# A change to a kernel

A Trainium2 kernel in raw Bass. Each change is traced through the code before it is run; then its result is given, and at the end why.

## The inputs

From the reference program:

~~~python
D_MODEL = 1024
BATCH = 1
SEQ = 2048
DEPTH = 1
DEC_BATCH = 8
DEC_SEQ = 1
PAST_LEN = 8192
PAGE_SIZE = 128
HEAD_DIM = 64
D_MIX = D_MODEL
A_HEADS = (D_MIX // 2) // HEAD_DIM
A_KV_HEADS = 1
B_HEADS = (D_MIX - A_HEADS * HEAD_DIM) // HEAD_DIM
B_KV_HEADS = 2
IDX_HEADS = 8
IDX_DIM = 64
TOPK_MAX = 256
ROPE_DIM = HEAD_DIM // 4
IDX_ROPE_DIM = IDX_DIM // 4
ROPE_THETA = 500000.0
N_META = 16
D_FF = ((8 * D_MODEL + 3 * 256 - 1) // (3 * 256)) * 256
Q_BLOCK = 128
LN_EPS = 1e-5
ALPHA = (2.0 * DEPTH) ** 0.25
BETA = (8.0 * DEPTH) ** -0.25
FORGET_BIAS_INIT = 3.0
FORGET_W_SCALE = 0.5
IN_SIZES = (A_HEADS * HEAD_DIM, A_KV_HEADS * HEAD_DIM, A_KV_HEADS * HEAD_DIM,
            IDX_HEADS * IDX_DIM, IDX_DIM, IDX_HEADS,
            B_HEADS * HEAD_DIM, B_KV_HEADS * HEAD_DIM, B_KV_HEADS * HEAD_DIM, B_HEADS)
N_IN = sum(IN_SIZES)
kernel_name = 'hybrid_dsa_fox_decode_step'
~~~

The reference program's inputs, by name, type and shape:

~~~text
x_prompt: float32 [1, 2048, 1024]
x_sample: float32 [8, 1, 1024]
cache_a_kv: float32 [1, 640, 128, 2, 1, 64]
cache_idx_k: float32 [1, 640, 128, 64]
cache_b_kv: float32 [1, 640, 128, 2, 2, 64]
cache_b_logf: float32 [1, 640, 128, 8]
page_table: int32 [8, 64]
meta: float32 [16, 1024]
ln_emb_g: float32 [1024]
ln_emb_b: float32 [1024]
w_in: float32 [1, 1024, 2000]
b_forget: float32 [1, 8]
w_o: float32 [1, 1024, 1024]
ln1_g: float32 [1, 1024]
ln1_b: float32 [1, 1024]
w_gate: float32 [1, 1024, 2816]
w_up: float32 [1, 1024, 2816]
w_down: float32 [1, 2816, 1024]
ln2_g: float32 [1, 1024]
ln2_b: float32 [1, 1024]
~~~

## The kernel

This version passes the check below. Parts that the changes do not touch are left out, as marked.

~~~python
from contextlib import ExitStack
import numpy as np
import concourse.bass as bass
from concourse import mybir
F32 = mybir.dt.float32
F32R = mybir.dt.float32r
I32 = mybir.dt.int32
ALU = mybir.AluOpType
ACT = mybir.ActivationFunctionType
AX = mybir.AxisListType
ds = bass.ds
P = 128
D = 1024
KD = D // P
N_META, SEQ, N_SAMPLE = 16, 2048, 8
TOTAL = N_META + SEQ
ALL = TOTAL + N_SAMPLE
TILES = -(-ALL // P)
ROWS = TILES * P
HD = 64
HEADS = 8
PAST, PAGE = 8192, 128
PAGES = PAST // PAGE
TOPK = 256
ROPE = 16
# ... lines 26 to 35 left out
def wait_alone(eng, semaphore, value):
    eng.wait_ge(semaphore, value)
# ... lines 38 to 41 left out
        self.eng, self.sem, self.n, self.base = eng, sem, 0, 0
# ... lines 43 to 45 left out
    def wait(self):
        self.eng.wait_ge(self.sem, self.base + self.n)
# ... lines 48 to 64 left out
def project(nc, X, RT, W_IN, LN_G, LN_B, BF, CONST, PN, QTA, QTB, KTD, HN, keep):
    ident, ones = keep["ident"], keep["ones"]
    with ExitStack() as ctx:
        def sb(name, shape, dt=F32):
            return ctx.enter_context(nc.sbuf_tensor(name, shape, dt))
        def sem(name):
            return ctx.enter_context(nc.semaphore(name))
# ... lines 72 to 145 left out
        block = ctx.enter_context(nc.Block())
        @block.sync
        def _(sp):
# ... lines 149 to 154 left out
            def load(t, p, i):
# ... lines 156 to 158 left out
                sp.dma_start(x_in[p][:], X[ds(t * P, P), :]).then_inc(x_here[p], 16)
                sp.dma_start(rt[p][:], RT[ds(t * P, P), :]).then_inc(x_here[p], 16)
# ... lines 161 to 165 left out
        def _(pool):
# ... lines 167 to 173 left out
            def stage(t, p, i):
                wait_alone(pool, h_done, t + 1)
                pool.dma_start(HN[ds(t * P, P), :], x_in[p][:]).then_inc(h_stored[p], 16)
                wait_alone(pool, lf_done, t + 1)
                pool.dma_start(PN[ds(t * P, P), :], pn[p][:]).then_inc(pn_stored[p], 16)
# ... lines 179 to 188 left out
            def store_q(t):
                wait_alone(pool, q_evac, 5 * (t + 1))
                pool.dma_start(QTA[ds(t * P, P), :], qaiT[:].rearrange("p a b c -> p (a b c)")).then_inc(q_stored, 16)
                pool.dma_start(QTB[ds(t * AUG, AUG), :], qbT[:].rearrange("p a b c -> p (a b c)")).then_inc(q_stored, 16)
                m, at = (N_META, 0) if is_first(t) else (P, t * P - (P - N_META))
                pool.dma_start(KTD[0:2, :, ds(at, m)].rearrange("a p n -> p a n"), kT[:, 0:2, 0:m]).then_inc(k_stored, 16)
                pool.dma_start(KTD[2:4, 0:AUG, ds(at, m)].rearrange("a p n -> p a n"), kT[0:AUG, 2:4, 0:m]).then_inc(k_stored, 16)
# ... lines 196 to 263 left out
        def _(act):
            def tile(t, p, i):
# ... lines 266 to 271 left out
                for j in range(PROJ_CHUNKS):
                    act.wait_ge(proj_ps, t * PROJ_CHUNKS + j + 1)
                    act.activation(pn[p][:, j * PROJ_W:(j + 1) * PROJ_W], pP[:, j, 0:PROJ_W], ACT.Copy).then_inc(pn_done, 1)
# ... lines 275 to 279 left out
                act.activation(sp_e[:], az[:], ACT.Exp, scale=-1.0).then_inc(act_own, 1)
# ... lines 281 to 285 left out
            def copy_h(t, p):
# ... lines 287 to 289 left out
                act.activation(hT[p][:].rearrange("p a b -> p (a b)"), pT[:].rearrange("p a b -> p (a b)"),
                               ACT.Copy).then_inc(hT_done, 1)
            def copy_q(t):
                if not is_first(t):
                    act.wait_ge(q_stored, 32 * t)
                for b in (0, 1, 3, 4):
# ... lines 296 to 299 left out
                    act.activation(out.rearrange("p a b -> p (a b)"), pQ[0:rows, b % 2, :], ACT.Copy).then_inc(q_evac, 1)
# ... lines 301 to 307 left out
        def _(v):
            ch = Chain(v, dve)
            def norm(t, p, turn):
                v.wait_ge(x_here[p], 32 * (turn + 1))
# ... lines 312 to 382 left out
BITS = 32
def count_at_least(v, out, x, cand, cnt):
    return v.tensor_scalar(out, x, cand.bitcast(F32), 0.0, ALU.is_ge, ALU.add, accum_out=cnt)
# ... lines 386 to 398 left out
    yield v.tensor_scalar(ties, x, least, 0.0, ALU.is_gt, ALU.add, accum_out=cnt)
# ... lines 400 to 406 left out
SPAN = 1024
TURNED = 4
class Tally:
    def __init__(self, first=0):
        self.n, self.base, self.outer = first, 0, []
    def at(self, more=0):
        return self.base + (self.n + more)
    def add(self, k=1):
        self.n += k
# ... lines 416 to 422 left out
def wait(eng, semaphore, value):
    if not isinstance(value, int) or value > 0:
        wait_alone(eng, semaphore, value)
def spans(width):
    parts = -(-width // SPAN)
    each = -(-width // (16 * parts)) * 16
    return [(c, min(each, width - c)) for c in range(0, width, each)]
QT = SEQ // P
def width(t):
    return (t + 1) * P + N_META
def attend(nc, PN, QTA, QTB, KTD, MASK, MT, keep):
    ident = keep["ident"]
    LATE = 32
    with ExitStack() as ctx:
        def sb(name, shape, dt=F32):
            return ctx.enter_context(nc.sbuf_tensor("at_" + name, shape, dt))
        def sem(name):
            return ctx.enter_context(nc.semaphore(name))
        ka_high = sb("ka_high", [P, TOTAL], F32R)
        ka_low = sb("ka_low", [P, TOTAL], F32R)
        ki_high = sb("ki_high", [P, TOTAL], F32R)
        ki_low = sb("ki_low", [P, TOTAL], F32R)
        kbT = sb("kbT", [P, 2, TOTAL])
        va = sb("va", [P, QT + 1, HD])
        vb = sb("vb", [P, QT + 1, 2 * HD])
        q_raw = sb("q_raw", [P, HEADS, P])
        q_a = sb("q_a", [P, HEADS, P], F32R)
        q_i = sb("q_i", [P, HEADS, P], F32R)
        qbT = sb("queries_b", [AUG, 2, 4, P])
        wi = [sb(f"wi{p}", [P, HEADS]) for p in range(2)]
        mask = sb("mask", [P, TOTAL])
        scores = [sb(f"scores{p}", [P, TOTAL]) for p in range(2)]
        cand = sb("cand", [P, 1], I32)
# ... lines 456 to 462 stand in the diff
        den = sb("den", [P, 2 * HEADS])
        rden = sb("rden", [P, 2 * HEADS])
        rsum = sb("rsum", [P, 2, P])
        mixT = sb("mixT", [P, 8, P])
        S = [ctx.enter_context(nc.psum_tensor(f"S{b}", [P, SPAN], F32)) for b in range(2)]
        tr = [ctx.enter_context(nc.psum_tensor(f"tr{b}", [P, 4, P], F32)) for b in range(2)]
        pv = [ctx.enter_context(nc.psum_tensor(f"pv{b}", [P, 2, P], F32)) for b in range(2)]
        kb_here = [sem(f"kb_here{part}") for part in range(2)]
        k_here = [sem(f"k_here{step}") for step in range(4)]
        k_split = sem("k_split")
        v_here = [sem(f"v_here{part}") for part in range(2)]
        raw_here = sem("raw_here")
        q_split = sem("q_split")
        qb_here = sem("qb_here")
        wi_here = sem("wi_here")
# ... lines 478 to 483 stand in the diff
        exp_done = sem("exp_done")
        tr_full = sem("tr_full")
        tr_copied = sem("tr_copied")
        pv_step = sem("pv_step")
        norm_step = sem("norm_step")
        rden_done = sem("rden_done")
        mix_stored = sem("mix_stored")
        COUNTS = ("full", "relu", "acc", "topk", "ttr", "exp", "tr", "pvs", "norm")
        FIRST_TOPK = TOPK // P - 1
# ... lines 493 to 495 left out
        def units(t):
            return len(spans(width(t)))
        def weighed(t, g):
            t, g = t + g // 4, g % 4
            return 4 * sum(range(2, t + 2)) + (g + 1) * (t + 2)
        def turned(t, g):
            return weighed(t, g) + max(0, 4 * t + g + 1)
        def has_next_scores(t):
# ... lines 504 to 513 stand in the diff
            return mask[:, TOTAL - width(t):TOTAL]
        def load_keys(queue, to, k, signal, first, last):
            rows = to.shape[0]
            queue.dma_start(to[:, first:last], KTD[k, 0:rows, first:last]).then_inc(signal, 16)
        block = ctx.enter_context(nc.Block())
        @block.sync
        def _(sp):
            def load_raw(t, a):
# ... lines 522 to 528 stand in the diff
            def load_wi(t, p):
                sp.dma_start(wi[p][:], PN[ds((t + 1) * P, P), WI:WI + HEADS]).then_inc(wi_here, 16)
            def store_mix(t):
# ... lines 532 to 559 stand in the diff
                    sp.dma_start(to[N_META:P, 0], PN[P:2 * P - N_META, c]).then_inc(v_here[0], 16)
                    sp.dma_start(to[:, 1], PN[2 * P - N_META:3 * P - N_META, c]).then_inc(v_here[0], 16)
            for t in range(QT):
                tile(t)
            wait(sp, norm_step, 4 * QT)
            store_mix(QT - 1)
            sp.wait_ge(mix_stored, 16 * QT)
        @block.gpsimd
        def _(pool):
            def split(q, turn):
                wait(pool, raw_here, turn * 64 + 64)
                pool.tensor_copy(q[:], q_raw[:]).then_inc(q_split, 1)
# ... lines 572 to 578 stand in the diff
                pool.tensor_copy(high[:, cols], low[:, cols].bitcast(F32)).then_inc(k_split, 1)
                pool.wait_ge(k_split, 2 * step + 1)
                pool.tensor_tensor(low[:, cols], low[:, cols].bitcast(F32), high[:, cols].bitcast(F32), ALU.subtract).then_inc(k_split, 1)
# ... lines 582 to 589 stand in the diff
                    pool.dma_start(to[0:N_META, QT], PN[P + SEQ - N_META:P + SEQ, c]).then_inc(v_here[1], 16)
            pool.dma_start(mask[:, 0:TOTAL - near], MASK[:, 0:TOTAL - near]).then_inc(mask_here[1], 16)
            for g in range(2):
# ... lines 593 to 619 stand in the diff
                        ins = pe.matmul(out[:, lo:lo + w], lhsT, rhs, start=(k == 0), stop=(k == len(passes) - 1))
# ... lines 621 to 627 stand in the diff
                                    for lo in range(0, w, 512)])
            def split_products(kind, q, high, low, W, n):
                for c, w in spans(W):
                    unit(kind, n, [(lo, min(512, w - lo), [(q, keys[:, c + lo:c + min(w, lo + 512)]) for keys in (high, low)])
                                   for lo in range(0, w, 512)])
            def turn(n, of):
                wait(pe, tr_copied, n["tr"].at(-state["ends"]))
                for h in range(4):
                    ins = pe.transpose(tr[state["tb"] % 2][:, h, :], of(h), ident[:])
                ins.then_inc(tr_full, 1)
                n["tr"].add()
                state["ends"] = 1
                state["tb"] += 1
            def turn_sums_and_late(n, slot, late):
                wait(pe, tr_copied, n["tr"].at(-1))
                for c in range(2):
                    for e in range(2):
                        h = slot + 2 * c + e
                        ins = pe.matmul(tr[state["tb"] % 2][e * HD:(e + 1) * HD, c, :], rden[:, h:h + 1].to_broadcast([P, HD]),
                                        ident[:], start=True, stop=True)
                ins.then_inc(tr_full, 1)
                for h in range(4):
                    ins = pe.matmul(tr[state["tb"] % 2][0:N_META, 2, h * LATE:(h + 1) * LATE], late(h), ident[:, P - LATE:P],
# ... lines 651 to 653 left out
                state["ends"] = 2
                state["tb"] += 1
            def weigh(blocks, W, n, values):
                nb = W // P
                grp, bank = state["group"] % 2, state["group"] % 2
                for two in pairs(blocks):
                    if two[0] == 0:
# ... lines 661 to 663 left out
                        if state["group"] == 0 or state["group"] == 4:
                            wait(pe, v_here[state["group"] // 4], 16 * (6, 4)[state["group"] // 4])
                    ready = state["turned"]
                    for kb in two:
                        turn(n, lambda h: probs[:, grp, h, kb * P:(kb + 1) * P])
                        state["turned"] = state["turned"] + [(kb, n["tr"].at(), state["block"] % TURNED)]
                        state["block"] += 1
                    over = two[-1] == nb - 1
                    if over:
                        wait(pe, rden_done, state["group"] + 1)
                        slot = 4 * (state["group"] % 4)
                        turn_sums_and_late(n, slot, lambda h: probs[:, grp, h, nb * P:nb * P + N_META])
                        ready = state["turned"]
                    for done, copied, at in ready:
                        wait(pe, tr_copied, copied)
                        turned_probs = pT[:, at, :].rearrange("p (c e n) -> p e c n", e=2, n=P)
                        for e in range(2):
                            ins = pe.matmul(pv[bank][e * HD:(e + 1) * HD], values(done, P), turned_probs[:, e],
                                            start=(done == 0), stop=False)
                        ins.then_inc(pv_step, 1)
                    state["turned"] = state["turned"][len(ready):]
                    if over:
                        wait(pe, tr_copied, n["tr"].at(-1))
                        late_probs = pT[0:N_META, state["block"] % TURNED, 0:4 * LATE].rearrange("p (c e n) -> p e c n", e=2, n=LATE)
                        for e in range(2):
                            ins = pe.matmul(pv[bank][e * HD:(e + 1) * HD, :, P - LATE:P], values(nb, N_META), late_probs[:, e],
                                            start=False, stop=True)
                        ins.then_inc(pv_step, 1)
                        state["block"] += 1
                        n["norm"].add(1)
# ... lines 694 to 705 stand in the diff
                if t == 0 or t == 2:
# ... lines 707 to 727 stand in the diff
        @block.scalar
        def _(act):
            state = dict(group=0, tb=0)
            n = {k: Tally() for k in COUNTS}
            def softmax(W, n, h):
                k = len(spans(W))
                n["ttr"].add(k)
                n["full"].add(k)
                wait(act, ttr_done, n["ttr"].at())
                slot = 4 * (state["group"] % 4) + h
                row = probs[:, state["group"] % 2, h, 0:W]
                act.activation(row, row, ACT.Exp, bias=nmax[:, slot:slot + 1], scale=-1.0,
                               accum_out=den[:, slot:slot + 1]).then_inc(exp_done, 1)
                n["exp"].add()
                if h == 3:
                    state["group"] += 1
            def copies(blocks, nb, n):
                for kb in blocks:
# ... lines 746 to 748 left out
                    act.activation(pT[:, n["pvs"].n % TURNED, :], tr[state["tb"] % 2][:].rearrange("p a b -> p (a b)"), ACT.Copy)\
                        .then_inc(tr_copied, 1)
                    n["pvs"].add()
                    state["tb"] += 1
                    if kb == nb - 1:
                        n["tr"].add(2)
                        wait(act, tr_full, n["tr"].at())
                        wait(act, pv_step, n["pvs"].at(1 - TURNED))
                        act.activation(pT[0:N_META, n["pvs"].n % TURNED, 0:4 * LATE], tr[state["tb"] % 2][0:N_META, 2, :], ACT.Copy)\
                            .then_inc(tr_copied, 1)
                        n["pvs"].add()
                        wait(act, norm_step, n["norm"].at())
# ... lines 761 to 792 stand in the diff
        @block.vector
        def _(v):
            state = dict(group=0, out=0)
            n = {k: Tally() for k in COUNTS}
            def logits(W, n, bias, h, read):
                grp = state["group"] % 2
                if h == 0:
                    wait(v, tr_full, read)
                slot = 4 * (state["group"] % 4) + h
                for k, (c, w) in enumerate(spans(W)):
                    b = n["full"].n % 2
                    n["full"].add()
                    wait(v, s_full, n["full"].at())
                    if k:
                        wait(v, ttr_done, n["ttr"].at())
                    v.tensor_tensor_reduce(probs[:, grp, h, c:c + w], S[b][:, 0:w], bias[:, c:c + w], -HD ** -0.5,
                                           nmax[:, slot:slot + 1] if k else 3.4e38, ALU.add, ALU.min,
                                           nmax[:, slot:slot + 1]).then_inc(ttr_done, 1)
                    n["ttr"].add()
                if h == 3:
                    state["group"] += 1
            def invert_sums(k):
                wait(v, exp_done, 4 * (k + 1))
                slots = slice(4 * (k % 4), 4 * (k % 4) + 4)
                v.reciprocal(rden[:, slots], den[:, slots]).then_inc(rden_done, 1)
            def normalise(first, n, t, g):
                wait(v, pv_step, weighed(t, g))
                wait(v, tr_copied, turned(t, g))
                o = pv[state["out"] % 2]
# ... lines 822 to 844 stand in the diff
                wait(v, topk_step, n["topk"].at())
            def search(t, steps):
                W = width(t)
                for step in steps:
                    if step == 0:
                        chained(n, v.memset(cand[:], 0))
                    chained(n, count_at_least(v, ties[:, 0:W], scores[t % 2][:, 0:W], cand[:], count[:]))
                    chained(n, judge(v, step, count[:], miss[:]))
                    chained(n, next_candidate(v, step, miss[:], cand[:]))
            def steps_beside(t, g, h):
# ... lines 855 to 870 stand in the diff
                        bias = scores[t % 2]
                        for ins in choose(v, bias[:, 0:W], ties[:, 0:W], cand[:], count[:], NEG):
# ... lines 873 to 880 stand in the diff
                            invert_sums(4 * t + g - 1)
                        if h == 2 and (t > 0 or g >= 2):
                            if g == 2 and t > 0:
# ... lines 884 to 891 stand in the diff
            for g in range(2):
                normalise(2 * g, n, QT - 1, 2 + g)
GROUPS = 5
GCOLS = -(-(SEQ + N_SAMPLE) // (2 * GROUPS)) * 2
FF_COLS = GROUPS * GCOLS
FC = D_FF // P
BLOCKS = -(-GCOLS // P)
def mix_out(nc, MT, HN, W_O, LN_G, LN_B, H1T, keep):
    ident = keep["ident"]
    with ExitStack() as ctx:
        def sb(name, shape, dt=F32):
            return ctx.enter_context(nc.sbuf_tensor(name, shape, dt))
        def sem(name):
            return ctx.enter_context(nc.semaphore(name))
# ... lines 906 to 932 left out
        def run(eng, body):
# ... lines 934 to 944 left out
        block = ctx.enter_context(nc.Block())
        @block.sync
        def _(sp):
# ... lines 948 to 951 left out
            def tile(t, p, i, ln):
# ... lines 953 to 955 left out
                sp.dma_start(mixT[p][:].rearrange("p a b -> p (a b)"), MT[ds(t * P, P), :]).then_inc(in_here[p], 16)
                sp.dma_start(hn[p][:], HN[ds(t * P, P), :]).then_inc(in_here[p], 16)
            run(sp, tile)
        @block.gpsimd
        def _(pool):
            pool.memset(eps[:], EPS).then_inc(eps_set, 1)
            def tile(t, p, i, ln):
                wait_alone(pool, t_copied, t + 1)
                to = H1T.rearrange("(k p) n -> p k n", p=P)
                if isinstance(t, int) and t == 0:
                    pool.dma_start(to[:, :, SEQ:FF_COLS], h1T[p][:, :, N_META:N_META + FF_COLS - SEQ]).then_inc(stored[p], 16)
                else:
                    pool.dma_start(to[:, :, ds(t * P - P, P)], h1T[p][:]).then_inc(stored[p], 16)
# ... lines 969 to 972 left out
        def _(pe):
            def turn(t, p):
# ... lines 975 to 995 left out
        def _(act):
            def copy(t, p, i):
# ... lines 998 to 1000 left out
                act.activation(h1T[p][:].rearrange("p a b -> p (a b)"), pt[p][:], ACT.Copy).then_inc(t_copied, 1)
# ... lines 1002 to 1010 left out
        def _(v):
            def tile(t, p, i, ln):
# ... lines 1013 to 1016 left out
                for j in range(2):
                    c = slice(j * 512, (j + 1) * 512)
                    v.scalar_tensor_tensor(out=z[p][:, c], in0=hn[p][:, c], scalar=ALPHA, in1=po[p][:, c],
                                           op0=ALU.mult, op1=ALU.add).then_inc(z_done, 1)
# ... lines 1021 to 1029 left out
                v.tensor_scalar(z[p][:], z[p][:], mv[:, 0:1], rs[:], ALU.subtract, ALU.mult).then_inc(ln_step, 1)
                v.wait_ge(ln_step, ln.at(4))
                v.tensor_tensor(z[p][:], z[p][:], g1[:], ALU.mult).then_inc(ln_step, 1)
# ... lines 1033 to 1036 left out
def feed_forward(nc, H1T, W_GATE, W_UP, W_DOWN, LN_G, LN_B, Y, keep):
    ident = keep["ident"]
    with ExitStack() as ctx:
        def sb(name, shape, dt=F32):
            return ctx.enter_context(nc.sbuf_tensor("ff_" + name, shape, dt))
        def sem(name):
            return ctx.enter_context(nc.semaphore("ff_" + name))
# ... lines 1044 to 1086 left out
        def run(eng, start, hidden, down, rows, ahead):
# ... lines 1088 to 1103 left out
            def block(g, r, half):
# ... lines 1105 to 1124 left out
        block = ctx.enter_context(nc.Block())
        @block.sync
        def _(sp):
# ... lines 1128 to 1137 left out
            def hidden(g, f, p, n, cols_next):
                wait_alone(sp, w_low_done, n["w"].at(-1))
                for m, src in enumerate((W_GATE, W_UP)):
                    to = w_raw[p][:, m * KD * P:(m + 1) * KD * P].rearrange("p (k n) -> p k n", n=P)
                    sp.dma_start(to, src.rearrange("(k p) n -> p k n", p=P)[:, :, ds(f * P, P)]).then_inc(w_here[p], 16)
            def down(g, d, p, n, cols_next):
                wait_alone(sp, w_low_done, n["w"].at(-1))
                for m in range(2):
                    part = slice(m * FC // 2, (m + 1) * FC // 2)
                    sp.dma_start(w_raw[p][:].rearrange("p (f n) -> p f n", n=P)[:, part],
                                 W_DOWN.rearrange("(f p) n -> p f n", p=P)[:, part, ds(d * P, P)]).then_inc(w_here[p], 16)
# ... lines 1149 to 1199 left out
        def _(act):
            def split(p, n, more, cols):
                act.wait_ge(w_here[p], (n["w"].at(more - AHEAD["w"]) - p) * 16 + 32)
                act.wait_ge(products, n["w"].at(more - 1))
                act.activation(w_high[p][:, 0:cols], w_raw[p][:, 0:cols], ACT.Copy).then_inc(w_high_done, 1)
            def split_h(g):
                act.wait_ge(h_here, g * 16 + 16)
                act.activation(h_high[:], zT[g % 2][:], ACT.Copy).then_inc(h_high_done, 1)
# ... lines 1208 to 1214 left out
            def hidden(g, f, p, n, cols_next):
# ... lines 1216 to 1220 left out
                act.activation(hid_high[:, ds(f, 1), :].squeeze(1), silu[:, p], ACT.Copy).then_inc(hid_high_done, 1)
# ... lines 1222 to 1235 left out
        def _(v):
            def split(p, n, more, cols):
                v.wait_ge(w_high_done, n["w"].at(more + 1))
                v.tensor_tensor(w_low[p][:, 0:cols], w_raw[p][:, 0:cols], w_high[p][:, 0:cols].bitcast(F32),
                                ALU.subtract).then_inc(w_low_done, 1)
# ... lines 1241 to 1249 left out
            def hidden(g, f, p, n, cols_next):
# ... lines 1251 to 1253 left out
                v.tensor_tensor(silu[:, p], silu[:, p], ps[p][:, 1, 0:GCOLS], ALU.mult).then_inc(hid_done, 1)
# ... lines 1255 to 1257 left out
            def down(g, d, p, n, cols_next):
# ... lines 1259 to 1261 left out
                v.scalar_tensor_tensor(out=zT[g % 2][:, ds(d, 1), :].squeeze(1), in0=zT[g % 2][:, ds(d, 1), :].squeeze(1), scalar=ALPHA,
                                       in1=ps[p][:, 0, 0:GCOLS], op0=ALU.mult, op1=ALU.add).then_inc(z_done, 1)
            def rows(g, r, half, m, n):
# ... lines 1265 to 1279 left out
                v.tensor_scalar(out, x, mv[0:m, 0:1], rs[0:m], ALU.subtract, ALU.mult).then_inc(ln_step, 1)
                v.wait_ge(ln_step, ln(4))
                v.tensor_tensor(out, out, g2[0:m], ALU.mult).then_inc(ln_step, 1)
                v.wait_ge(ln_step, ln(5))
                v.tensor_tensor(out, out, b2[0:m], ALU.add).then_inc(y_done, 1)
            for semaphore, first in ((w_low_done, "w"), (hid_done, "hid"), (hid_low_done, "hid"), (z_done, "z"), (y_done, "y")):
                v.sem_inc(semaphore, AHEAD[first])
            v.wait_ge(consts, 32)
            run(v, start, hidden, down, rows, ahead)
NB = N_SAMPLE
# ... lines 1290 to 1292 left out
SPLIT_W = PAST // SPLIT + 1
# ... lines 1294 to 1296 left out
SLOTS = 3
def decode(nc, PN, PAGES, CACHE_A, CACHE_I, CACHE_B, CACHE_LF, CONST, PMOD, EXPAND, OWN, SEQS, SC, MT, keep):
    ident, ones = keep["ident"], keep["ones"]
    with ExitStack() as ctx:
        def sb(name, shape, dt=F32):
            return ctx.enter_context(nc.sbuf_tensor("de_" + name, shape, dt))
        def sem(name):
            return ctx.enter_context(nc.semaphore("de_" + name))
        after = sb("after", [P, P])
# ... lines 1306 to 1314 left out
        q_i = sb("q_i", [P, NB, HEADS])
        q_a = sb("q_a", [HD, NB, HEADS])
# ... lines 1317 to 1322 left out
        scores = work[0:NB]
        spread = sb("spread", [P, SPLIT_W])
        chosen = sb("chosen", [P, SPLIT_W])
        ties = sb("ties", [P, SPLIT_W])
# ... lines 1327 to 1337 left out
        relu = sb("relu", [P, 2, 2, 512])
# ... lines 1339 to 1359 left out
        S = ctx.enter_context(nc.psum_tensor("de_S", [P, 4, 512], F32))
# ... lines 1361 to 1395 left out
        topk_step = sem("topk_step")
        total_ps = sem("total_ps")
        moved = sem("moved")
        last = sem("last")
# ... lines 1400 to 1407 left out
        def kind(n):
# ... lines 1409 to 1415 left out
        def slots(n):
            first = SLOTS * (n - 1)
# ... lines 1418 to 1422 left out
        block = ctx.enter_context(nc.Block())
        @block.sync
        def _(sp):
# ... lines 1426 to 1434 left out
            sp.dma_start(SC, scores).then_inc(moved, 16)
            sp.wait_ge(moved, 16)
            sp.dma_start(spread[:], SC.rearrange("b (c n) -> (b c) n", n=SPLIT_W)).then_inc(moved, 16)
            sp.wait_ge(topk_step, 3 * BITS + 8)
            sp.dma_start(SC.rearrange("b (c n) -> (b c) n", n=SPLIT_W), chosen[:]).then_inc(moved, 16)
            sp.wait_ge(moved, 48)
            sp.dma_start(scores, SC).then_inc(moved, 16)
# ... lines 1442 to 1446 left out
        def _(pool):
# ... lines 1448 to 1450 left out
            def gather(to, rows, at, signal):
                pool.indirect_dma_start(to, None, rows, bass.IndirectOffsetOnAxis(ap=at, axis=0)).then_inc(signal, 16)
# ... lines 1453 to 1474 left out
        def _(pe):
            def turn(unit, count, of, rows=P):
# ... lines 1477 to 1517 left out
            def products_i(G):
# ... lines 1519 to 1522 left out
                for j in range(4):
                    for g in range(2):
                        half = slice(g * HD, (g + 1) * HD)
# ... lines 1526 to 1544 left out
            def add_up(k):
                pe.wait_ge(topk_step, counted(k))
                pe.matmul(total, (sooner if k == BITS + 1 else same)[:], count[:], start=True, stop=True).then_inc(total_ps, 1)
# ... lines 1548 to 1638 left out
            pe.wait_ge(last, 6)
# ... lines 1640 to 1644 left out
        def _(act):
            def copy_keys(unit, slot, rows):
                act.wait_ge(tr_full, unit + 1)
                act.activation(kT[0:rows, slot, :], tr[0:rows, unit % 2, :], ACT.Copy).then_inc(tr_copied, 1)
# ... lines 1649 to 1652 left out
            act.activation(q_i[:], heads(0, P), ACT.Copy).then_inc(new_copied, 1)
            act.activation(q_b[:], heads(64, P), ACT.Copy, scale=HD ** -0.5).then_inc(new_copied, 1)
            act.activation(q_a[:], heads(128, HD), ACT.Copy, scale=HD ** -0.5).then_inc(new_copied, 1)
            act.activation(kn_i[:], tr[0:HD, 0, 192:200], ACT.Copy).then_inc(new_copied, 1)
            act.activation(kn_a[:], tr[0:HD, 0, 200:208], ACT.Copy).then_inc(new_copied, 1)
            act.activation(kn_b[:], tr[:, 0, 208:216], ACT.Copy).then_inc(new_copied, 1)
            for u in range(2):
                act.activation(w_sel[:, u, 4 * u:4 * u + 4], tr[:, 0, 216 + 4 * u:220 + 4 * u], ACT.Copy).then_inc(new_copied, 1)
# ... lines 1661 to 1663 left out
            act.activation(relu_new[:], new_ps[:, 0:2], ACT.Relu, scale=HD ** -0.5 * HEADS ** -0.5).then_inc(relu_new_done, 1)
# ... lines 1665 to 1689 left out
            def copy_p(n):
                if n >= 2:
                    act.wait_ge(pv_done, n - 1)
                for u in range(2):
                    unit = unit_p(n, u)
                    act.wait_ge(tr_full, unit + 1)
                    act.activation(pT[:, n % 2, u], tr[:, unit % 2, :].rearrange("p (r j h) -> p r j h", r=4, j=4)[:, :, :, 0:HEADS],
                                   ACT.Copy).then_inc(tr_copied, 1)
# ... lines 1698 to 1707 left out
            for x in range(6):
                act.wait_ge(last_ps, 3 if x < 3 else 6)
                g, u = (None, x) if x < 2 else divmod(x - 2, 2)
                first, count_h, c0 = (0, HEADS, 0) if g is None else (4 * g, 4, 4 + 2 * g)
# ... lines 1712 to 1718 left out
        def _(v):
            v.memset(S[:], 0.0).then_inc(cleared, 1)
            v.memset(pw[:], 0.0).then_inc(cleared, 1)
            v.wait_ge(const_here, 8 * 16)
            for k, (at, n, units) in enumerate(((0, 16, PAGE // RUN_B), (NB * 16, 8, PAGE // RUN_A), (NB * 24, 4, PAGE // RUN_I))):
                cols = slice(at, at + NB * n)
                v.tensor_scalar(runs[:, cols], pages[:, cols], float(units), pmod[:, k:k + 1], ALU.mult, ALU.add).then_inc(runs_done, 1)
# ... lines 1726 to 1731 left out
            v.tensor_tensor(st_w[:, :, 0:HEADS], new[:, WI:WI + HEADS].unsqueeze(1).to_broadcast([NB, 4, HEADS]),
                            own[:].unsqueeze(2).to_broadcast([NB, 4, HEADS]), ALU.mult).then_inc(staged, 1)
            v.tensor_tensor(lf_later[0:NB].rearrange("p (b h) -> p b h", b=NB),
                            new[:, FL:FL + HEADS].unsqueeze(1).to_broadcast([NB, NB, HEADS]),
                            ident[0:NB, 0:NB].unsqueeze(2).to_broadcast([NB, NB, HEADS]), ALU.mult).then_inc(staged, 1)
            v.memset(work[:], 0.0).then_inc(cleared, 1)
            v.wait_ge(cleared, 3)
            v.memset(scores, NEG).then_inc(cleared, 1)
# ... lines 1740 to 1749 left out
            v.tensor_copy(scores[:, NEW:NEW + 1], new_ps[0:NB, 6:7]).then_inc(i_scored, 1)
            for G in range(1, GROUPS_I, 2):
                c, hf, _ = of_group(G)
                v.wait_ge(i_w, G + 1)
                to = scores[:, 4 * c * SPLIT_W:(4 * c + 4) * SPLIT_W].rearrange("b (c n) -> b c n", n=SPLIT_W)[:, :, 0:SPLIT_W - 1]
                to = to.rearrange("b c (p r g) -> b c p r g", r=8, g=2)
# ... lines 1756 to 1791 left out
            def peak(n):
# ... lines 1793 to 1798 left out
                v.reduce_max(m_now[:], S[:, 2 * (n % 2):2 * (n % 2) + 2, :], AX.X).then_inc(m_step, 1)
# ... lines 1800 to 1807 left out
                v.tensor_scalar(neg_m[:], m_now[:], -1.0, None, ALU.mult).then_inc(m_step, 1)
                v.wait_ge(m_step, 4 * n + 4)
                v.tensor_copy(m_old[k][:], m_now[:]).then_inc(m_done, 1)
            def update(n):
                k, w = kind(n), P if kind(n) == "b" else HD
                done = (min(n + 1, 15) if n < 16 else 15) + 2 * n
                v.wait_ge(exp_done, n + 1)
                v.tensor_tensor(den[k][:], den[k][:], shrink[:], ALU.mult).then_inc(upd, 1)
                v.wait_ge(upd, done + 1)
                v.tensor_tensor(den[k][:], den[k][:], den_now[:], ALU.add).then_inc(upd, 1)
                v.wait_ge(upd, done + 2)
# ... lines 1819 to 1826 left out
            def counts(k):
                if k < BITS:
                    if k == 0:
                        v.wait_ge(moved, 32)
                        v.memset(cand[:], 0).then_inc(topk_step, 1)
                    v.wait_ge(topk_step, 3 * k + 1)
                    count_at_least(v, chosen[:], spread[:], cand[:], count[:]).then_inc(topk_step, 1)
# ... lines 1834 to 1839 left out
            def decide(k):
# ... lines 1841 to 1847 left out
                else:
                    done = 3 * BITS + 4
# ... lines 1850 to 1890 left out
def build_program(nc, a, o):
# ... lines 1892 to 1894 left out
    QTA = scratch("QTA", [ROWS, 8 * P])
# ... lines 1896 to 1912 left out
def shape_constants():
# ... lines 1914 to 1917 left out
    half = ROPE // 2
# ... lines 1919 to 1971 left out
~~~

## The check

Each version is built for the chip and then run in the instruction-level simulator with its race detector on. The run must end, and the outputs must be finite and agree with the reference within bounds. A version can fail by a data race, a semaphore race, a deadlock, NaN or inf, wrong values, a read of memory that it has not written, or a refusal by the build. The simulator fills memory that was never written with NaN and refuses most reads of bytes that still belong to an earlier tile.

## Change 1, to the kernel above

~~~diff
--- before.py
+++ after.py
@@ -456,7 +456,7 @@
         miss = sb("miss", [P, 1], I32)
         count = sb("count", [P, 1])
         relu = sb("relu", [P, 2, SPAN + 16])
-        ties = relu[:].rearrange("p a b -> p (a b)")
+        ties = sb("ties", [P, TOTAL])
         probs = sb("probs", [P, 2, 4, TOTAL])
         nmax = sb("nmax", [P, 2 * HEADS])
         pT = sb("pT_sb", [P, TURNED, 4 * P])
@@ -478,6 +478,7 @@
         mask_here = [sem(f"mask_here{part}") for part in range(2)]
         s_full = sem("s_full")
         relu_done = sem("relu_done")
+        weighted = sem("weighted")
         acc_done = sem("acc_done")
         topk_step = sem("topk_step")
         ttr_done = sem("ttr_done")
@@ -504,10 +505,14 @@
             return FIRST_TOPK <= t + 1 < QT
         def searched(t):
             return (3 * BITS + 1 + CHOOSE_STEPS) * max(0, t + 1 - FIRST_TOPK) + (t >= FIRST_TOPK)
+        def index_units(t):
+            return HEADS * units(t + 1) if has_next_scores(t) else 0
         def before(t):
             b = sum(units(u) for u in range(t))
-            i = sum(HEADS * units(u + 1) for u in range(t) if has_next_scores(u))
+            i = sum(index_units(u) for u in range(t))
             return dict(full=16 * b + i, ttr=16 * b, acc=i)
+        def splits(t, a):
+            return 2 * (2 * t - 1) if not a else 2 * (2 * t + 2 if t < QT - 1 else 2 * t + 1)
         def share(nb, j, parts):
             return range(nb * j // parts, nb * (j + 1) // parts)
         def mask_of(t):
@@ -522,7 +527,7 @@
                 for half in range(2):
                     for e in range(2):
                         to = q_raw[half * HD:(half + 1) * HD].rearrange("p (c e) n -> p e c n", e=2)[:, e]
-                        sp.dma_start(to, QTA[ds((t + 1) * P + e * HD, HD), a * 512:(a + 1) * 512].rearrange("p (c n) -> p c n", c=4))\
+                        sp.dma_start(to, QTA[ds((t + 1) * P + e * HD, HD), (1 - a) * 512:(2 - a) * 512].rearrange("p (c n) -> p c n", c=4))\
                             .then_inc(raw_here, 16)
             def load_b(t):
                 sp.dma_start(qbT[:].rearrange("p a b c -> p (a b c)"), QTB[ds((t + 1) * AUG, AUG), :]).then_inc(qb_here, 16)
@@ -532,28 +537,31 @@
                 sp.dma_start(MT[ds((t + 1) * P, P), :], mixT[:].rearrange("p a b -> p (a b)")).then_inc(mix_stored, 16)
             def tile(t):
                 now = before(t)
+                if t + 2 < QT:
+                    wait(sp, q_split, splits(t, 1))
+                    load_raw(t + 2, 0)
+                    wait(sp, acc_done, now["acc"])
+                    load_wi(t + 2, t % 2)
                 if t + 1 < QT:
-                    wait(sp, q_split, t * 4 + 2)
+                    wait(sp, q_split, splits(t + 2, 0) if t + 2 < QT else splits(t, 1))
                     load_raw(t + 1, 1)
-                    wait(sp, acc_done, now["acc"])
-                    load_wi(t + 1, (t + 1) % 2)
-                    wait(sp, q_split, t * 4 + 4)
-                    load_raw(t + 1, 0)
                 if t > 0:
                     wait(sp, norm_step, 4 * t)
                     store_mix(t - 1)
                 if t + 1 < QT:
-                    wait(sp, s_full, now["full"] + 8 * units(t))
+                    wait(sp, s_full, now["full"] + 8 * units(t) + index_units(t))
                     load_b(t + 1)
             near = width(1)
             load_b(0)
             for g in range(2):
                 load_keys(sp, kbT[0:AUG, g], 2 + g, kb_here[0], 0, near)
+            load_raw(1, 0)
             sp.dma_start(mask[:, TOTAL - near:TOTAL], MASK[:, TOTAL - near:TOTAL]).then_inc(mask_here[0], 16)
-            load_raw(0, 0)
-            for k, to in enumerate((ka_low, ki_low)):
-                load_keys(sp, to[:].bitcast(F32), k, k_here[k], 0, near)
-            load_wi(0, 0)
+            for k, to in ((1, ki_low), (0, ka_low)):
+                load_keys(sp, to[:].bitcast(F32), k, k_here[1 - k], 0, near)
+            load_wi(1, 1)
+            wait(sp, q_split, 2)
+            load_raw(0, 1)
             with nc.allow_non_contiguous_dma(reason="rows of 256 and 512 bytes"):
                 for to, c in ((va, slice(VA, VA + HD)), (vb, slice(VB, VB + P))):
                     sp.dma_start(to[0:N_META, 0], PN[0:N_META, c]).then_inc(v_here[0], 16)
@@ -572,7 +580,25 @@
                 wait(pool, q_split, turn * 2 + 1)
                 low = slice(HD, P)
                 pool.tensor_tensor(q[low], q_raw[low], q[low].bitcast(F32), ALU.subtract).then_inc(q_split, 1)
-            split(q_a, 0)
+            def sum_scores(t):
+                done = before(t - 1)
+                if t >= FIRST_TOPK + 2:
+                    wait(pool, ttr_done, done["ttr"])
+                if t == FIRST_TOPK:
+                    wait(pool, mask_here[0], 16)
+                elif t == FIRST_TOPK + 1:
+                    wait(pool, mask_here[1], 16)
+                wait(pool, q_split, splits(t - 1, 1))
+                k = done["acc"]
+                for h in range(HEADS):
+                    for c, w in spans(width(t)):
+                        k += 1
+                        wait(pool, weighted, k)
+                        if k > 1:
+                            wait(pool, acc_done, k - 1)
+                        pool.tensor_tensor(scores[t % 2][:, c:c + w], relu[:, (k - 1) % 2, 0:w],
+                                           (scores[t % 2] if h else mask_of(t))[:, c:c + w], ALU.add).then_inc(acc_done, 1)
+            split(q_i, 0)
             def split_keys(step, k, cols):
                 high, low = ((ka_high, ka_low), (ki_high, ki_low))[k]
                 pool.wait_ge(k_here[step], 16)
@@ -582,8 +608,9 @@
                 pool.wait_ge(k_split, 2 * step + 2)
             near = width(1)
             pool.wait_ge(q_split, 2)
-            for k in range(2):
-                split_keys(k, k, slice(0, near))
+            for k in (1, 0):
+                split_keys(1 - k, k, slice(0, near))
+            split(q_a, 1)
             with nc.allow_non_contiguous_dma(reason="rows of 256 and 512 bytes"):
                 for to, c in ((va, slice(VA, VA + HD)), (vb, slice(VB, VB + P))):
                     pool.dma_start(to[:, 2:QT], PN[3 * P - N_META:P + SEQ - N_META, c].rearrange("(k p) n -> p k n", p=P)).then_inc(v_here[1], 16)
@@ -593,27 +620,30 @@
                 load_keys(pool, kbT[0:AUG, g], 2 + g, kb_here[1], near, TOTAL)
             for k, to in ((1, ki_low), (0, ka_low)):
                 load_keys(pool, to[:].bitcast(F32), k, k_here[3 - k], near, TOTAL)
-            for t in range(QT - 1):
-                if t == 1:
-                    pool.wait_ge(q_split, 6)
+            for t in range(QT):
+                if has_next_scores(t):
+                    sum_scores(t + 1)
+                if t == 0:
+                    wait(pool, q_split, 4)
                     for step, k in ((2, 1), (3, 0)):
                         split_keys(step, k, slice(near, TOTAL))
-                wait(pool, s_full, before(t)["full"])
-                split(q_i, t * 2 + 1)
-                wait(pool, s_full, before(t + 1)["full"])
-                split(q_a, t * 2 + 2)
+                turn = 2 * t + 2
+                if t + 2 < QT:
+                    wait(pool, s_full, before(t)["full"] + 8 * units(t) + index_units(t))
+                    split(q_i, turn)
+                    turn += 1
+                if t + 1 < QT:
+                    wait(pool, s_full, before(t + 1)["full"])
+                    split(q_a, turn)
         @block.tensor
         def _(pe):
-            state = dict(kind="ttr", run=0, group=0, tb=0, block=0, turned=[], ends=1)
+            state = dict(last=[], group=0, tb=0, block=0, turned=[], ends=1)
             n = {k: Tally() for k in COUNTS}
             def unit(kind, n, matmuls):
-                if state["kind"] != kind:
-                    state["before"], state["kind"], state["run"] = state["kind"], kind, 0
                 sems = {"ttr": ttr_done, "relu": relu_done}
-                if state["run"] < 2 and "before" in state:
-                    wait(pe, sems[state["before"]], n[state["before"]].at(state["run"] - 1))
-                else:
-                    wait(pe, sems[kind], n[kind].at(-1))
+                if len(state["last"]) == 2:
+                    other, value = state["last"][0]
+                    wait(pe, sems[other], value)
                 out = S[n["full"].n % 2]
                 for lo, w, passes in matmuls:
                     for k, (lhsT, rhs) in enumerate(passes):
@@ -621,7 +651,7 @@
                 ins.then_inc(s_full, 1)
                 n["full"].add()
                 n[kind].add()
-                state["run"] += 1
+                state["last"] = [*state["last"][-1:], (kind, n[kind].at())]
             def logits_b(g, h, W, n):
                 for c, w in spans(W):
                     unit("ttr", n, [(lo, min(512, w - lo), [(qbT[:, g, h, :], kbT[0:AUG, g, c + lo:c + min(w, lo + 512)])])
@@ -694,12 +724,12 @@
                         state["group"] += 1
             def values(g):
                 return (lambda kb, keys: vb[0:keys, kb, g * HD:(g + 1) * HD]) if g < 2 else (lambda kb, keys: va[0:keys, kb, :])
-            def indexer(t):
+            def indexer(t, h):
                 if has_next_scores(t):
-                    wait(pe, q_split, t * 4 + 4)
-                    wait(pe, k_split, 4 if t < 1 else (6 if t < 2 else 8))
-                    for h in range(HEADS):
-                        split_products("relu", q_i[:, h, :], ki_high, ki_low, width(t + 1), n)
+                    if h == 0:
+                        wait(pe, q_split, splits(t + 1, 0))
+                        wait(pe, k_split, 2 if t < 1 else 6)
+                    split_products("relu", q_i[:, h, :], ki_high, ki_low, width(t + 1), n)
             def tile(t):
                 W = width(t)
                 wait(pe, qb_here, t * 16 + 16)
@@ -707,21 +737,18 @@
                     wait(pe, kb_here[t // 2], 32)
                 for g in range(4):
                     if g == 2:
-                        if t >= FIRST_TOPK:
-                            indexer(t)
-                        wait(pe, q_split, t * 4 + 2)
-                        wait(pe, k_split, 2 if t < 2 else 8)
+                        wait(pe, q_split, splits(t, 1))
+                        wait(pe, k_split, 4 if t < 2 else 8)
                     for h in range(4):
                         if g < 2:
                             logits_b(g, h, W, n)
+                            indexer(t, 4 * g + h)
                         else:
                             split_products("ttr", q_a[:, 4 * (g - 2) + h, :], ka_high, ka_low, W, n)
                         if g > 0:
                             weigh(share(t + 1, h, 4), W, n, values(g - 1))
                         elif t > 0:
                             weigh(share(t, h, 4), width(t - 1), n, values(3))
-                if t < FIRST_TOPK:
-                    indexer(t)
             for t in range(QT):
                 tile(t)
             weigh(range(QT), width(QT - 1), n, values(3))
@@ -761,32 +788,32 @@
                         act.activation(rsum[:], tr[state["tb"] % 2][:, 0:2], ACT.Copy).then_inc(tr_copied, 1)
                         n["norm"].add(1)
                         state["tb"] += 1
-            def relus(W, n):
+            def relus(t, h, W, n):
                 for c, w in spans(W):
-                    b = n["full"].n % 2
+                    s, b = n["full"].n % 2, n["relu"].n % 2
                     n["full"].add()
                     wait(act, s_full, n["full"].at())
                     wait(act, acc_done, n["acc"].at(-1))
-                    act.activation(relu[:, b, 0:w], S[b][:, 0:w], ACT.Relu, scale=HD ** -0.5 * HEADS ** -0.5).then_inc(relu_done, 1)
+                    act.activation(relu[:, b, 0:w], S[s][:, 0:w], ACT.Relu, scale=HD ** -0.5 * HEADS ** -0.5).then_inc(relu_done, 1)
                     n["relu"].add()
+                    wait(act, relu_done, n["relu"].at())
+                    act.activation(relu[:, b, 0:w], relu[:, b, 0:w], ACT.Copy, scale=wi[t % 2][:, h:h + 1]).then_inc(weighted, 1)
                     n["acc"].add()
-            def indexer(t):
+            def indexer(t, h):
                 if has_next_scores(t):
-                    wait(act, topk_step, searched(t))
-                    for h in range(HEADS):
-                        relus(width(t + 1), n)
+                    if h == 0:
+                        wait(act, wi_here, 16 * (t + 1))
+                    relus(t + 1, h, width(t + 1), n)
             def tile(t):
                 for g in range(4):
-                    if g == 2 and t >= FIRST_TOPK:
-                        indexer(t)
                     for h in range(4):
                         if g > 0:
                             copies(share(t + 1, h, 4), t + 1, n)
                         elif t > 0:
                             copies(share(t, h, 4), t, n)
                         softmax(width(t), n, h)
-                if t < FIRST_TOPK:
-                    indexer(t)
+                        if g < 2:
+                            indexer(t, 4 * g + h)
             for t in range(QT):
                 tile(t)
             copies(range(QT), QT, n)
@@ -822,23 +849,6 @@
                 v.tensor_tensor(mixT[:, first:first + 2, :], o[:], rsum[:], ALU.mult).then_inc(norm_step, 1)
                 n["norm"].add()
                 state["out"] += 1
-            def index_scores(t):
-                if t == FIRST_TOPK + 1:
-                    wait(v, mask_here[1], 16)
-                wait(v, wi_here, t * 16 + 16)
-                for h in range(HEADS):
-                    for c, w in spans(width(t)):
-                        b = n["full"].n % 2
-                        n["full"].add()
-                        n["relu"].add()
-                        wait(v, relu_done, n["relu"].at())
-                        if h:
-                            wait(v, acc_done, n["acc"].at(1 - units(t)))
-                        v.scalar_tensor_tensor(out=scores[t % 2][:, c:c + w], in0=relu[:, b, 0:w], scalar=wi[t % 2][:, h:h + 1],
-                                               in1=(scores[t % 2] if h else mask_of(t))[:, c:c + w], op0=ALU.mult, op1=ALU.add)\
-                            .then_inc(acc_done, 1)
-                        n["acc"].add()
-                wait(v, acc_done, n["acc"].at())
             def chained(n, ins):
                 ins.then_inc(topk_step, 1)
                 n["topk"].add()
@@ -855,16 +865,13 @@
                 half = BITS // 2
                 if g >= 2:
                     first = (4 * (g - 2) + h) * half // 8
-                    return t + 1, range(first, first + half // 8) if FIRST_TOPK < t + 1 < QT else ()
-                if t == FIRST_TOPK:
-                    first = (4 * g + h) * BITS // 8
-                    return t, range(first, first + BITS // 8)
+                    return t + 1, range(first, first + half // 8) if has_next_scores(t) else ()
                 first = half + (4 * g + h) * half // 8
-                return t, range(first, first + half // 8) if t > FIRST_TOPK else ()
+                return t, range(first, first + half // 8) if t >= FIRST_TOPK else ()
             def tile(t):
                 W = width(t)
-                if t == 0:
-                    wait(v, mask_here[0], 16)
+                if t == 0 or t == 2:
+                    wait(v, mask_here[t // 2], 16)
                 bias = mask_of(t)
                 for g in range(4):
                     if g == 2 and t >= FIRST_TOPK:
@@ -873,8 +880,8 @@
                             chained(n, ins)
                         if t == FIRST_TOPK:
                             chained(n, v.tensor_tensor(bias[:, 0:W], bias[:, 0:W], mask_of(t), ALU.min))
-                        if has_next_scores(t):
-                            index_scores(t + 1)
+                    if g == 2:
+                        wait(v, acc_done, before(t + 1)["acc"])
                     for h in range(4):
                         search(*steps_beside(t, g, h))
                         if h == 1 and t + g > 0:
@@ -884,8 +891,8 @@
                                 wait(v, mix_stored, t * 16)
                             normalise((0, 2, 4, 6)[g], n, t, g - 2)
                         logits(W, n, bias, h, turned(t, g - 2) if t > 0 or g >= 2 else 0)
-                if t < FIRST_TOPK and has_next_scores(t):
-                    index_scores(t + 1)
+                        if g < 2 and has_next_scores(t):
+                            n["full"].add(units(t + 1))
             for t in range(QT):
                 tile(t)
             invert_sums(4 * QT - 1)
~~~

### Trace

1. The diff, in order.
 - `ties` leaves the `relu` alias and becomes its own [128, 2064] fp32 tensor.
 - Semaphore `weighted` is new.
 - `index_units` and `splits` supply new counts.
 - `load_raw` swaps the column halves, so a=0 is the index query and a=1 the attention query.
 - SP: `tile` loads index query t+2 and `wi` t+2, then attention query t+1. The preamble is reordered, with `load_wi(1, 1)`.
 - Pool: `sum_scores` adds on GpSimd, with new split and key order.
 - PE: the `S` release goes through `state["last"]`, and the indexer is interleaved per head.
 - ACT: `relus` gains a weighting Copy reading `wi`, and its `topk_step` wait goes.
 - Vector: `index_scores` goes, the search is redistributed, and `full` is advanced by hand.

2. Space. Bytes per partition: keys 33024, kbT 16512, va and vb 13056, q_raw, q_a, q_i and qbT 16384, mask and scores 24768, relu 8320, ties 8256, probs 66048, pT 8192, rsum and mixT 5120. With small tensors this is about 200,000. The `keep` tensors are left out, but `ident` is 512. The Trainium skill's SBUF page gives about 208 KiB usable, or 212992. The margin exceeds 11 KB, so it fits.

3. Do the split counts match the turns? The first split is `split(q_i, 0)` for tile 1, ending at 2, and `splits(1,0)` = 2. `split(q_a, 1)` for tile 0 ends at 4, and `splits(0,1)` = 4. Loop t=0 has turn 2 (q_i tile 2, ends 6 = `splits(2,0)`) and turn 3 (q_a tile 1, ends 8 = `splits(1,1)`). At t=13, turn 29 ends at 60 = `splits(14,1)`. At t=14 only turn 30 runs, ending at 62, and `splits(15,1)` = 2·31 = 62. All agree.

4. Is `q_raw` overwritten early, or does `raw_here` see two loads at once? SP loads (1,0), waits `q_split` 2, loads (0,1), waits 4, loads (2,0), waits 6, loads (1,1). Every load follows the split of the previous contents, and that split waited for its full 64. One load is outstanding at a time. The closing line is `wait(sp, q_split, splits(t, 1))`.

5. Key splits. The order is ki near (2), ka near (4), ki rest (6), ka rest (8). The indexer at t=0 needs width(1)=272=near and waits 2; at t=1 it needs 400 and waits 6. Attention waits 4 for t<2, then 8. `k_here[1 - k]` and `k_here[3 - k]` match steps 0,1 and 2,3. This closes.

6. PSUM `S`. `state["last"]` keeps two (kind, count) pairs, and a third unit waits for the entry two back, which used the same slot. ACT advances `full` in softmax and again in `relus`. Vector advances it by `units(t + 1)` after each head in g<2. PE issues logits then indexer in that same order, so parities agree, including t=14, where units are 2 and then 3. Release comes from the Relu through `relu_done` or the reduction through `ttr_done`, both after the read. No conflict.

7. `relu` buffers. For item m (from 0), ACT waits `acc_done` ≥ m-1, which frees item m-2 in slot m%2. The in-place Copy waits `relu_done`, then Pool waits `weighted` = m+1 and reads `(k - 1) % 2` = m%2. Pool touches only SBUF. The dropped `topk_step` wait protected the old alias, which no longer exists.

8. `scores`. `sum_scores(t+1)` writes slot (t+1)%2, last the bias of tile t-1. Pool waits `ttr_done` for `before(t)["ttr"]`, covering all tiles below t, when t+1≥3; earlier tiles never used that slot as bias. Vector waits `acc_done` `before(t + 1)` before searching tile t+1. The mask's far part is waited for by Pool at tile 2 and by Vector at t=2. Closed.

9. Is there a cycle? In loop 0, Pool's `sum_scores(1)` needs ACT, which needs PE with `q_split` 2 and `k_split` 2, both issued earlier. Pool's later split waits `s_full` 8+8=16, reached by PE in g<2. Vector's wait at g==2 needs only that same chain. At t=15 nothing new is indexed. No cycle.

10. `wi`. The buffer: `load_wi(t + 2, t % 2)` follows `wait(sp, acc_done, now["acc"])`, where `before(t)["acc"]` covers scores for tiles up to t, so the old contents of `wi[t % 2]` have been read. The storage is safe from overwriting.

11. Can `wi_here` collect from two loads while ACT waits? ACT runs `wait(act, wi_here, 16 * (t + 1))` in `indexer(t)`, reading tile t+1's weights. Take t=0. The preamble issues `load_wi(1, 1)`, SP waits `q_split` 2, loads (0,1), issues the small v loads, and enters tile 0. There it waits `q_split` 4, issues `load_raw(2, 0)`, skips the `acc_done` wait (value 0), and issues `load_wi(2, 0)`. No wait on `wi_here` before this makes SP wait for the first `wi` load: `q_split` 4 comes from Pool's splits, which wait for `raw_here`, not for `wi_here` or ACT. Both loads increment `wi_here`, and ACT waits for 16.

12. Does queue order close it? Both loads go through SP. The Trainium skill's page "DMA: Bandwidth & Descriptors" says completion is not FIFO per issuing engine, and that two DMAs in flight sharing one semaphore can pass a wait before the first has landed. Each load spans 128 partitions, spreading its +1 increments over 16 engines, so if both are in flight, early engines of load 2 can stand in for late ones of load 1.

13. Middle trip, t=5. SP waits `q_split` `splits(5,1)` = 24, which follows `sum_scores(5)` on Pool, and then `acc_done` `before(5)["acc"]`. Both show that ACT consumed loads for tiles 1 to 5. The load for tile 6 was issued in SP's tile 4, and SP has not waited on `wi_here` for it. SP then issues tile 7's load while ACT has yet to wait for 16·6=96. The same order repeats until the last pair, tiles 14 and 15, at t=13. The old order issued `load_wi(t + 1)` only after tile t's scores were done, so one load was in flight; fetching two ahead, `load_wi(t + 2)` no longer waits for tile t+1's scores.

14. Weighing. Layout, counts, PSUM turns and Pool sums close. The open place is likely `wi_here`: unless something orders the two loads, ACT's wait for 16(t+1) can be met by increments of load t+1 or of load t+2. A stale `wi` read would follow from it, but the ambiguous wait would be the primary fault. The forecast is a semaphore race reported on `wi_here`.

Verdict before the run: it fails with a semaphore race (chance of passing: 10 in 100).

### Result

The version deadlocked.

~~~text
DeadlockException: Deadlock detected!
simulate(): machine quiescent with 15 timeline(s) still parked — deadlock:
  Core 0: PE waits for ACT, ACT waits for PE.
  The program has branches, so an instruction said to be still to come may never run.
  Core 0: PE is stuck at I-8661 (Matmult, kernel.py:650): relu_done (Sem146) is 176 and must be >= 177. ACT I-13172 (Activation, kernel.py:797) would add 1, but comes 8 instructions after I-13159, where ACT is stuck; 23 more instructions would add to it.
  Core 0: ACT is stuck at I-13159 (EventSemaphore, just before kernel.py:776): tr_full (Sem152) is 516 and must be >= 517. PE I-8671 (Matmult, kernel.py:666) would add 1, but comes 8 instructions after I-8661, where PE is stuck; 155 more instructions would add to it.
  Core 0: DVE is stuck at I-17806 (CustomDveAnt, kernel.py:835): s_full (Sem145) is 516 and must be >= 518. PE I-8664 (Matmul
~~~

## Trying a fix

PE lacks `relu_done` 177 and ACT lacks `tr_full` 517; the DVE line is cut. Before tile 14, `before(14)["acc"]` = 8·(6·1 + 8·2) = 176 and full = 16·21 + 176 = 512. `width(15)` = 2064 gives three spans, so PE issues two logits units and two index units (`s_full` 516); the third waits for the first Relu. ACT does that Relu only after `copies`, whose transposes PE issues in `weigh`, after `indexer`. The change's placement closes this cycle, which step 9 missed; with at most two spans, index units wait only for logits. PE must issue `weigh` before `indexer`, as ACT consumes them; that keeps every count and the `S` order. Separately, as a precaution for `wi_here` from step 11, SP waits for the earlier load.

~~~diff
--- before.py
+++ after.py
@@ -542,4 +542,5 @@
                     load_raw(t + 2, 0)
                     wait(sp, acc_done, now["acc"])
+                    wait(sp, wi_here, 16 * (t + 1))
                     load_wi(t + 2, t % 2)
                 if t + 1 < QT:
@@ -743,5 +744,4 @@
                         if g < 2:
                             logits_b(g, h, W, n)
-                            indexer(t, 4 * g + h)
                         else:
                             split_products("ttr", q_a[:, 4 * (g - 2) + h, :], ka_high, ka_low, W, n)
@@ -750,4 +750,6 @@
                         elif t > 0:
                             weigh(share(t, h, 4), width(t - 1), n, values(3))
+                        if g < 2:
+                            indexer(t, 4 * g + h)
             for t in range(QT):
                 tile(t)
~~~

The transposes now precede the third index unit, so ACT can finish `copies` and `softmax` and release `S`. `weigh` uses no `S`, so parities hold. When SP issues load t+2, t+1 loads have been issued, so its wait for 16(t+1) can be met, and later increments come after those ACT counts. No space is added. The risk left is a fault in tiles 14 and 15 that the deadlock hid, or one in a left-out line. Chance of passing: 85 in 100.

The patched version passed the check.

The run confirms that the reordered version, not run on a chip, ends with right values. That order cures the deadlock. The try's "index units wait only for logits" is false: with one span, the wait falls on an earlier head's Relu, which is harmless. The `wi_here` wait was not tested alone. The try's "PE must" is too strict: ACT could be reordered instead, which was not run. Its `full` counts would need adjusting only if `indexer` went ahead of `softmax`.

## Why change 1 failed

In-order engines deadlock when each stands at a wait whose increment lies behind the other's wait; that follows from the printed order of waits. Before the change both engines ran the whole indexer at the same place, before group 2 or at the end of tile 0. A chip would hang too (not run): the Trainium skill's "Debugging Trainium Hangs" lists unsatisfiable semaphore waits as a cause.

The trace in hindsight. Step 9 went wrong. It tested loop 0, said "At t=15 nothing new is indexed. No cycle.", and skipped t=14. Step 6 had already noted "units are 2 and then 3" there, but checked only slot parity and the source of the release. It accepted "PE issues logits then indexer in that same order" without placing `weigh` and `copies` among them. Writing out one t=14 head for both engines would have shown the cycle. Step 14 then listed the PSUM turns as closed, though the wait for `relu_done` 177 is such a turn.

Steps 11 to 13 pointed at `wi_here`, but the failure was the deadlock, and the message names no race. Their counts hold: SP issues `load_wi(2, 0)` after no wait on `wi_here`. The run does not show that two loads were in flight together, since SP first waits for the split of a query that was loaded later on the same queue. Step 13's "so one load was in flight" is not so at the start: the old order had no wait for the first `wi` load before it issued the second, and was safe there because its first wait counted both. That does not make the forecast right. The patched version orders the loads, so its pass does not settle whether the checker would have reported them.

To carry over. When work is interleaved on several in-order engines, write out each engine's order of waits and increments for each kind of trip, the one with the most units included. Check that no wait, a slot's release included, needs an increment that another engine reaches only after something the waiting engine issues later.
